# A change to a kernel

A Trainium2 kernel in Tile for eight cores. Each change is traced through the code before it is run; then its result is given, and at the end why.

## The inputs

From the reference program:

~~~python
D_MODEL = 1024
BATCH = 1
SEQ = 1024
DEPTH = 1
D_MIX = D_MODEL
D_A = D_MIX // 2
D_B = D_MIX - D_A
N_HEADS_A = 8
HEAD_DIM_A = D_A // N_HEADS_A
N_GROUPS_B = 8
GROUP_DIM_B = D_B // N_GROUPS_B
CHUNK = 128
CONV_WIDTH = 31
D_IN = 2 * D_A + 2 * D_B
D_FF = -(-8 * D_MODEL // (3 * 256)) * 256
N_MOD = 6
EPS = 1e-6
kernel_name = "hybrid_sgu_conformer_conv_adaln_block"
_drawn_inputs = setup_float32
def setup_float32(seed: int = 0) -> dict:
    key = jax.random.key(0)
    ks = jax.random.split(key, 24)
    f32 = jnp.float32
    nrm = lambda k, shape, s: jax.random.normal(k, shape, f32) * s
    L = DEPTH
    return {
        "x": jax.random.normal(ks[0], (BATCH, SEQ, D_MODEL), f32),
        "c": jax.random.normal(ks[1], (BATCH, D_MODEL), f32),
        "ada_w": nrm(ks[2], (L, D_MODEL, N_MOD * D_MODEL), D_MODEL ** -0.5),
        "ada_b": nrm(ks[3], (L, N_MOD * D_MODEL), 0.02),
        "norm1_g": 1.0 + nrm(ks[4], (L, D_MODEL), 0.05),
        "w_in": nrm(ks[5], (L, D_MODEL, D_IN), D_MODEL ** -0.5),
        "b_in": nrm(ks[6], (L, D_IN), 0.02),
        "a_ln_g": 1.0 + nrm(ks[7], (L, D_A), 0.05),
        "a_ln_b": nrm(ks[8], (L, D_A), 0.02),
        "a_spatial_w": nrm(ks[9], (L, N_HEADS_A, CHUNK, CHUNK), CHUNK ** -0.5),
        "a_spatial_b": 1.0 + nrm(ks[10], (L, N_HEADS_A, CHUNK), 0.1),
        "b_conv_w": nrm(ks[11], (L, CONV_WIDTH, D_B), CONV_WIDTH ** -0.5),
        "b_conv_b": nrm(ks[12], (L, D_B), 0.02),
        "b_gn_g": 1.0 + nrm(ks[13], (L, D_B), 0.05),
        "b_gn_b": nrm(ks[14], (L, D_B), 0.02),
        "out_norm_a_g": 1.0 + nrm(ks[15], (L, D_A), 0.05),
        "out_norm_b_g": 1.0 + nrm(ks[16], (L, D_B), 0.05),
        "w_out": nrm(ks[17], (L, D_MIX, D_MODEL), D_MIX ** -0.5),
        "norm2_g": 1.0 + nrm(ks[18], (L, D_MODEL), 0.05),
        "w_ffn_in": nrm(ks[19], (L, D_MODEL, 2 * D_FF), D_MODEL ** -0.5),
        "w_ffn_out": nrm(ks[20], (L, D_FF, D_MODEL), D_FF ** -0.5),
        "ada_f_w": nrm(ks[21], (D_MODEL, 2 * D_MODEL), D_MODEL ** -0.5),
        "ada_f_b": nrm(ks[22], (2 * D_MODEL,), 0.02),
        "norm_f_g": 1.0 + nrm(ks[23], (D_MODEL,), 0.05),
    }
def setup_float32(seed=0):
    import zlib
    import numpy as np
    out = dict(_drawn_inputs(seed))
    spreads = {}
    factors = {'b_in': 6.08,
     'a_ln_g': 5.605,
     'a_ln_b': 31.421,
     'b_conv_b': 6.118,
     'b_gn_g': 2.796,
     'b_gn_b': 8.0,
     'out_norm_a_g': 3.285,
     'out_norm_b_g': 3.325,
     'a_spatial_b': 3.05,
     'norm2_g': 4.228,
     'ada_f_b': 2.718}
    for name, (base, spread) in spreads.items():
        noise = np.random.default_rng([zlib.crc32(name.encode()), seed]).standard_normal(out[name].shape)
        drawn = base * np.exp(spread * noise) if base else spread * noise
        out[name] = __import__('jax').numpy.asarray(drawn.astype(out[name].dtype))
    for name, factor in factors.items():
        out[name] = (out[name] * factor).astype(out[name].dtype)
    return out
def setup_inputs():
    return {k: jnp.asarray(v).astype(jnp.bfloat16) for k, v in setup_float32(0).items()}
~~~

## The kernel

This version passes the check below.

~~~python
import numpy as np
import ml_dtypes
import concourse.bass as bass
import concourse.tile as tile
from concourse import mybir
from concourse.libnrt import get_dma_mask_from_physical, logical_to_physical_core_id, PhysicalAddress
from concourse.replica_groups import get_hbm_peer
BF = mybir.dt.bfloat16
F32 = mybir.dt.float32
ALU = mybir.AluOpType
ACT = mybir.ActivationFunctionType
EPS = 1e-6
ALL8 = ("core_a", "core_b", "hbm")
GRP = [list(range(8))]
def input_shard_spec():
    return {
        "c": (None, ALL8),
        "ada_w": (None, ALL8, None),
        "ada_f_w": (ALL8, None),
    }
def _pack(parts):
    off, o = {}, 0
    for n, a in parts:
        off[n] = (o, o + a.shape[1])
        o += a.shape[1]
    return np.concatenate([a for _, a in parts], 1).astype(ml_dtypes.bfloat16), off
def _consts():
    p = np.arange(128)
    ident = np.eye(128, dtype=np.float32)
    same = (p[:, None] // 64 == p[None, :] // 64).astype(np.float32)
    cm = ident - same / 64.0
    ones = np.ones((128, 128), np.float32)
    sel1 = np.zeros((128, 4), np.float32)
    for q in range(36):
        sel1[q, q % 4] = 1.0
    sel2 = np.zeros((128, 12), np.float32)
    for q in range(96):
        sel2[q, q % 12] = 1.0
    gm2 = np.zeros((128, 2), np.float32)
    gm2[0:64, 0] = 1.0 / 64
    gm2[64:128, 1] = 1.0 / 64
    a = _pack([("ident", ident), ("cm", cm), ("ones", ones), ("sel1", sel1), ("sel2", sel2), ("gm2", gm2)])
    bf = ml_dtypes.bfloat16
    blk = np.zeros((8, 512), np.float32)
    for h in range(8):
        blk[h, 64 * h:64 * h + 64] = 0.5
    return a, blk.astype(bf)
def kernel(tc: tile.TileContext, ins: dict, outs: list) -> None:
    E = mybir.EngineType
    with tc.manual_schedule(engines={E.PE, E.Activation, E.DVE, E.Pool, E.SP}):
        _body(tc, ins, outs)
def _body(tc, ins, outs):
    nc = tc.nc
    V, S, T, G, Y = nc.vector, nc.scalar, nc.tensor, nc.gpsimd, nc.sync
    (ca, coffa), blka = _consts()
    ctaba = nc.inline_tensor(ca)
    blktab = nc.inline_tensor(blka)
    hm = np.ones((8, 128), np.float32)
    hm[0, :] = 0.0
    hmtab = nc.inline_tensor(hm)
    SYNC = mybir.DependencyInfo(mybir.DependencyClass.Sync, mybir.DependencyReason.DATA)
    def gate(dma, ev):
        tc.add_manual_dep(dma.ins, ev.ins.name, SYNC, reason="load order")
    with tc.sbuf_pool(name="w", bufs=1) as wp, tc.sbuf_pool(name="s", bufs=1) as sp, \
            tc.sbuf_pool(name="rot", bufs=2) as rp, tc.psum_pool(name="ps", bufs=8) as pp:
        def ps(shape, dt=F32, name="ps"):
            return pp.tile(shape, dt, tag="ps", name=name)
        G1 = sp.tile([36, 512], BF, name="G1")
        G2a = sp.tile([96, 256], BF, name="G2a")
        G2b = sp.tile([96, 256], BF, name="G2b")
        h2p = sp.tile([128, 8, 128], BF, name="h2p")
        rcv = sp.tile([128, 1024], BF, name="rcv")
        every = wp.tile([128, 7, 1024], BF, name="every")
        with tc.collective(replica_groups=GRP, shared_outs=[G1[:], G2a[:], G2b[:], h2p[:], rcv[:], every[:]], sems=16, stream="a") as cc:
            _main(tc, ins, outs, cc, G1, G2a, G2b, h2p, rcv, every, locals())
def _main(tc, ins, outs, cc, G1, G2a, G2b, h2p, rcv, every, env):
    nc = tc.nc
    V, S, T, G, Y = nc.vector, nc.scalar, nc.tensor, nc.gpsimd, nc.sync
    wp, sp, rp, ps, gate = env["wp"], env["sp"], env["rp"], env["ps"], env["gate"]
    ctaba, blktab, hmtab, coffa = (env[n] for n in ("ctaba", "blktab", "hmtab", "coffa"))
    if True:
        ccol = sp.tile([128, 1], BF, name="ccol")
        Y.dma_start(out=ccol[:], in_=ins["c"][:, :].rearrange("o p -> p o"))
        xm = sp.tile([128, 1024], BF, name="xm", tag="xm")
        xh = sp.tile([32, 1024], BF, name="xh", tag="xh")
        pida = nc.scalar.partition_id()
        S.dma_start(out=xm[:], in_=ins["x"][0, bass.ds(pida * 128, 128), :])
        S.preload_act_table_set("sigmoid_and_others")
        csta = wp.tile([128, ctaba.shape[1]], BF, name="csta")
        G.dma_start(out=csta[:], in_=ctaba[:, :])
        cwr = sp.tile([128, 128], BF, name="cwr")
        ada1 = wp.tile([128, 2048], BF, name="ada1", tag="ada1")
        Y.dma_start(out=ada1[:, 0:1024], in_=ins["ada_w"][0, :, 0:1024])
        Y.dma_start(out=ada1[:, 1024:2048], in_=ins["ada_w"][0, :, 1024:2048])
        pid = nc.sync.partition_id()
        hs = nc.sync.snap((pid * 128 + 992) % 1024)
        Y.dma_start(out=xh[:], in_=ins["x"][0, bass.ds(hs, 32), :])
        Y.dma_start(out=cwr[0:124, :], in_=ins["b_conv_w"][0].rearrange("k (j i) -> (k j) i", i=128))
        Y.dma_start(out=cwr[124:128, :], in_=ins["b_conv_b"][0].rearrange("(j i) -> j i", i=128))
        def cs(n):
            a, b = coffa[n]
            return csta[:, a:b]
        ident = cs("ident")
        vr = sp.tile([24, 128], BF, name="vr")
        hmk = sp.tile([128, 1], F32, name="hmk")
        G.dma_start(out=vr[0:8, :], in_=ins["norm1_g"][0].rearrange("(r i) -> r i", i=128))
        G.dma_start(out=vr[8:24, :], in_=ins["b_in"][0].rearrange("(r i) -> r i", i=128))
        G.dma_start(out=G1[32:36, :], in_=ins["ada_b"][0, 0:2048].rearrange("(p f) -> p f", f=512))
        pidg = nc.gpsimd.partition_id()
        G.dma_start(out=hmk[:], in_=hmtab[bass.ds(pidg, 1), :].rearrange("o p -> p o"))
        vec = {"norm1_g": 0, "b_in": 8}
        vec2 = {"norm2_g": 0, "b_gn_b": 8, "out_norm_b_g": 12, "b_gn_g": 16}
        w_in = wp.tile([128, 8, 2048], BF, name="w_in", tag="w_in")
        wi = ins["w_in"][0].rearrange("(k p) n -> p k n", p=128)
        def ld_win(a, b):
            return Y.dma_start(out=w_in[:, :, a:b], in_=wi[:, :, a:b])
        ld_win(1536, 1792)
        binr = sp.tile([1, 1024], BF, name="binr", tag="binr")
        Y.dma_start(out=binr[:], in_=ins["b_in"][0:1, 0:1024])
        warm = sp.tile([128, 512], BF, name="warm", tag="cvs")
        V.memset(warm[:], 0.0)
        pwm = ps([128, 512], name="pwm")
        for _ in range(7):
            T.matmul(pwm[:], warm[:, 0:128], warm[:], start=True, stop=True)
        def keep_warm(n):
            pw_ = ps([128, 384], name="pw_")
            for _ in range(n):
                T.matmul(pw_[:], ident, csta[:, 0:384], start=True, stop=True)
        mh = sp.tile([128, 2], F32, name="mh")
        V.memset(mh[:], -0.5)
        ss2 = sp.tile([128, 3], F32, name="ss2")
        ss3 = sp.tile([128, 4], F32, name="ss3")
        V.memset(ss2[:], EPS)
        V.memset(ss3[:], EPS)
        ssx = sp.tile([128, 3], F32, name="ssx")
        ssh = sp.tile([32, 3], F32, name="ssh")
        V.memset(ssx[:], EPS)
        V.memset(ssh[:], EPS)
        S1 = sp.tile([128, 16], BF, name="S1")
        V.memset(S1[:], 0.0)
        sgc = sp.tile([128, 1], F32, name="sgc")
        S.activation(sgc[:], ccol[:], ACT.Sigmoid)
        V.tensor_tensor(S1[:, 0:16:5], ccol[:].to_broadcast([128, 4]), sgc[:].to_broadcast([128, 4]), ALU.mult)
        pc1 = ps([4, 512], name="pc1")
        for j in range(4):
            evp = T.matmul(pc1[:], S1[:, 4 * j:4 * j + 4], ada1[:, 512 * j:512 * j + 512], start=j == 0, stop=j == 3)
        def fin_rsq(ssa, ssb, scale, eps, name):
            P = ssa.shape[0]
            t = sp.tile([P, 1], F32, name=name + "_t")
            V.tensor_scalar(t[:], ssa, scale, eps, ALU.mult, ALU.add)
            if ssb is not None:
                V.scalar_tensor_tensor(t[:], ssb, scale, t[:], ALU.mult, ALU.add)
            r = sp.tile([P, 1], F32, name=name + "_r")
            G.tensor_tensor(r[:], t[:], mh[0:P, 0:1], ALU.pow)
            return r
        junk = sp.tile([128, 1024], BF, name="junk")
        junk2 = sp.tile([32, 1024], BF, name="junk2", tag="x2")
        def sq_sum(eng, o, i_, acc):
            if eng is S:
                S.activation(o, i_, ACT.Square, scale=1.0 / 32, accum_out=acc)
            else:
                V.scalar_tensor_tensor(o, i_, 1.0 / 1024, i_, ALU.mult, ALU.mult, accum_out=acc)
        def rstd(ss, name):
            P = ss.shape[0]
            t = sp.tile([P, 1], F32, name=name + "_t")
            V.tensor_reduce(t[:], ss[:], mybir.AxisListType.X, ALU.add)
            r = sp.tile([P, 1], F32, name=name)
            G.tensor_tensor(r[:], t[:], mh[0:P, 0:1], ALU.pow)
            return r
        sq_sum(S, junk[:, 0:384], xm[:, 0:384], ssx[:, 0:1])
        sq_sum(V, junk[:, 384:1024], xm[:, 384:1024], ssx[:, 1:2])
        rx = rstd(ssx, "rx")
        mine1 = sp.tile([4, 512], BF, name="mine1")
        ev1 = S.activation(mine1[:], pc1[:], ACT.Copy)
        inc = cc.remote_dma_broadcast_einops(G1[0:32, :], mine1[:], remote_sem=cc.sems[0], repeat="R p f -> S (R p) f")
        cc.wait_inc(cc.sems[0], inc, acquire=[G1[:]])
        sq_sum(S, junk2[:, 0:384], xh[:, 0:384], ssh[:, 0:1])
        sq_sum(V, junk2[:, 384:1024], xh[:, 384:1024], ssh[:, 1:2])
        rxh = rstd(ssh, "rxh")
        dx = sp.tile([128, 128], BF, name="dx")
        V.tensor_scalar(dx[:], ident, rx[:], None, ALU.mult)
        pv = ps([128, 24], BF, name="pv")
        T.transpose(pv[:], vr[:], ident[0:24, 0:24])
        vc = sp.tile([128, 24], F32, name="vc")
        S.activation(vc[:], pv[:], ACT.Copy)
        cw2 = sp.tile([128, 3, 32, 2], BF, name="cw2")
        cw3 = sp.tile([128, 32], F32, name="cw3")
        cdg = wp.tile([128, 4, 32, 128], BF, name="cdg", tag="big")
        cmb = cs("cm").rearrange("p (c d) -> p c d", d=2).unsqueeze(1).to_broadcast([128, 16, 64, 2])
        def build_cdg(j, h):
            n = 16 - h
            V.tensor_tensor(cdg[:, j, 16 * h:16 * h + n, :].rearrange("p k (c d) -> p k c d", d=2), cmb[:, 0:n],
                            cw2[:, j, 16 * h:16 * h + n, :].unsqueeze(2).to_broadcast([128, n, 64, 2]), ALU.mult)
        def build_cdg3(a, b):
            for k in range(a, b):
                S.activation(cdg[:, 3, k, :], cs("cm"), ACT.Copy, scale=cw3[:, k:k + 1])
        keep_warm(6)
        px = []
        pts = [ps([128, 2, 160], name="px") for _ in range(4)]
        for k in range(8):
            px.append(pts[k // 2][:, k % 2, :])
        pcc = ps([128, 4, 4], name="pcc")
        for b in range(4):
            T.matmul(pcc[:, b, :], G1[:, 128 * b:128 * b + 128], cs("sel1")[0:36, :], start=True, stop=True)
        A1 = sp.tile([128, 8], F32, name="A1")
        B1 = sp.tile([128, 8], F32, name="B1")
        V.scalar_tensor_tensor(A1[:].rearrange("p (q b) -> p q b", q=2), pcc[:, :, 2:4].rearrange("p b q -> p q b"), 1.0,
                               vc[:, 0:8].rearrange("p (q b) -> p q b", q=2), ALU.add, ALU.mult)
        V.tensor_copy(B1[:].rearrange("p (q b) -> p q b", q=2), pcc[:, :, 0:2].rearrange("p b q -> p q b"))
        dxh = sp.tile([32, 32], BF, name="dxh")
        V.tensor_scalar(dxh[:], ident[0:32, 0:32], rxh[:], None, ALU.mult)
        for k in range(8):
            T.matmul(px[k][:, 32:160], xm[:, 128 * k:128 * k + 128], dx[:], start=True, stop=True)
        for k in range(8):
            T.matmul(px[k][:, 0:32], xh[:, 128 * k:128 * k + 128], dxh[:], start=True, stop=True)
        pcw = ps([128, 128], BF, name="pcw")
        T.transpose(pcw[:], cwr[:], ident)
        def col(n, i):
            return vc[:, vec[n] + i:vec[n] + i + 1]
        vr2 = sp.tile([76, 128], BF, name="vr2")
        gate(ld_win(1024, 1280), ev1)
        ld_win(1792, 2048)
        Y.dma_start(out=vr2[0:8, :], in_=ins["norm2_g"][0].rearrange("(r i) -> r i", i=128))
        Y.dma_start(out=vr2[8:12, :], in_=ins["b_gn_b"][0].rearrange("(r i) -> r i", i=128))
        ld_win(1280, 1536)
        Y.dma_start(out=vr2[12:16, :], in_=ins["out_norm_b_g"][0].rearrange("(r i) -> r i", i=128))
        Y.dma_start(out=vr2[16:20, :], in_=ins["b_gn_g"][0].rearrange("(r i) -> r i", i=128))
        for a in (0, 4):
            Y.dma_start(out=w_in[:, a:a + 4, 512:1024], in_=wi[:, a:a + 4, 512:1024])
        Y.dma_start(out=vr2[20:52, :], in_=ins["ada_b"][0, 2048:6144].rearrange("(r i) -> r i", i=128))
        Y.dma_start(out=vr2[52:68, :], in_=ins["ada_f_b"][:].rearrange("(r i) -> r i", i=128))
        ld_win(0, 512)
        Y.dma_start(out=vr2[68:76, :], in_=ins["norm_f_g"][:].rearrange("(r i) -> r i", i=128))
        ada2 = wp.tile([128, 6144], BF, name="ada2", tag="ada2")
        w_out = wp.tile([128, 8, 1024], BF, name="w_out")
        wod = ins["w_out"][0].rearrange("(k p) n -> p k n", p=128)
        h1 = sp.tile([128, 8, 160], BF, name="h1", tag="h1")
        korder = (0, 2, 1, 3, 4, 6, 5, 7)
        for k in korder:
            if k in (2, 3, 6, 7):
                S.activation(h1[:, k, :], px[k], ACT.Identity, bias=B1[:, k:k + 1], scale=A1[:, k:k + 1])
            else:
                evh1 = V.tensor_scalar(h1[:, k, :], px[k], A1[:, k:k + 1], B1[:, k:k + 1], ALU.mult, ALU.add)
        for e in range(2):
            V.tensor_copy(cw2[:, :, :, e], pcw[:].rearrange("p (k j) -> p j k", j=4)[:, 0:3, :])
        V.tensor_copy(cw3[:], pcw[:, 3:128:4])
        bcol = sp.tile([128, 4], BF, name="bcol")
        V.tensor_copy(bcol[:], pcw[:, 124:128])
        lng = sp.tile([128, 512], BF, name="lng")
        G.dma_start(out=lng[:], in_=ins["a_ln_g"][0:1, :].partition_broadcast(128))
        lnb = sp.tile([128, 512], BF, name="lnb")
        G.dma_start(out=lnb[:], in_=ins["a_ln_b"][0:1, :].partition_broadcast(128))
        sbt = sp.tile([8, 128], BF, name="sbt")
        G.dma_start(out=sbt[:], in_=ins["a_spatial_b"][0])
        blk = sp.tile([8, 512], BF, name="blk")
        G.dma_start(out=blk[:], in_=blktab[:, :])
        gab = sp.tile([128, 512], BF, name="gab")
        G.dma_start(out=gab[:], in_=ins["out_norm_a_g"][0:1, :].partition_broadcast(128))
        yT = sp.tile([128, 4, 160], BF, name="yT")
        pgs = {}
        for j, part in ((0, 1), (1, 1), (0, 0), (1, 0), (2, 1), (3, 1), (2, 0), (3, 0)):
            if part:
                if j == 0:
                    for i in range(2):
                        pgs[i] = (ps([128, 160], name="pgg"), rp.tile([128, 160], BF, name="sg"))
                    for k in korder:
                        for i in range(2):
                            T.matmul(pgs[i][0][:], w_in[:, k, 1536 + 128 * i:1664 + 128 * i], h1[:, k, :], start=k == 0, stop=k == 7)
                elif j > 1:
                    pgs[j] = (ps([128, 160], name="pgg"), rp.tile([128, 160], BF, name="sg"))
                    for k in korder:
                        T.matmul(pgs[j][0][:], w_in[:, k, 1536 + 128 * j:1664 + 128 * j], h1[:, k, :], start=k == 0, stop=k == 7)
                pg, sg = pgs[j]
                S.activation(sg[:], pg[:], ACT.Sigmoid, bias=col("b_in", 12 + j))
                build_cdg3(4 * j, 4 * j + 4)
                build_cdg(j // 2, j % 2)
            else:
                pv_ = ps([128, 160], name="pgv")
                for k in korder:
                    T.matmul(pv_[:], w_in[:, k, 1024 + 128 * j:1152 + 128 * j], h1[:, k, :], start=k == 0, stop=k == 7)
                V.scalar_tensor_tensor(yT[:, j, :], pv_[:], col("b_in", 8 + j), pgs[j][1][:], ALU.add, ALU.mult)
                ev_ = V.tensor_scalar(yT[:, j, 0:32], yT[:, j, 0:32], hmk[:], None, ALU.mult)
                if j == 0:
                    evy = ev_
        pcv = {}
        cvs = sp.tile([128, 4, 128], BF, name="cvs", tag="cvs")
        sq = sp.tile([128, 4, 128], BF, name="sq")
        yz = sp.tile([128, 4, 128], BF, name="yz")
        yb = sp.tile([128, 4, 128], BF, name="yb")
        ybg = sp.tile([128, 4, 128], BF, name="ybg")
        ysb = sp.tile([128, 4, 128], BF, name="ysb")
        rsj = sp.tile([128, 4, 2], F32, name="rsj")
        vej = sp.tile([128, 4, 2], F32, name="vej")
        gst = sp.tile([128, 4, 128], BF, name="gst")
        def conv(j, a, b):
            if a == 0:
                pcv[j] = ps([128, 128], name="pcv")
            for k in range(a, b):
                T.matmul(pcv[j][:], cdg[:, j, k, :], yT[:, j, k + 2:k + 130], start=k == 0, stop=k == 30)
        def gn_sq(j):
            S.activation(sq[:, j, :], pcv[j][:], ACT.Square, bias=cbc[:, j:j + 1])
            V.tensor_scalar(cvs[:, j, :], pcv[j][:], cbc[:, j:j + 1], None, ALU.add)
        def gn_var(j):
            pvar = ps([128, 2], name="pvar")
            T.matmul(pvar[:], sq[:, j, :], cs("gm2"), start=True, stop=True)
            V.tensor_scalar(vej[:, j, :], pvar[:], EPS, None, ALU.add)
            G.tensor_tensor(rsj[:, j, :], vej[:, j, :], mh[:], ALU.pow)
        def gn_stat(j):
            V.tensor_copy(gst[:, j, :].rearrange("p (g i) -> p g i", g=2), rsj[:, j, :].unsqueeze(2).to_broadcast([128, 2, 64]))
        def gn_pex(j):
            pex = ps([128, 128], name="pex")
            T.matmul(pex[:], gst[:, j, :], ident, start=True, stop=True)
            return pex
        def gn_silu(j, pex):
            if pex is not None:
                V.scalar_tensor_tensor(yz[:, j, :], pex[:], col2("b_gn_g", j), cvs[:, j, :], ALU.mult, ALU.mult)
            sg2 = sp.tile([128, 128], BF, name="sg2_%d" % j)
            S.activation(sg2[:], yz[:, j, :], ACT.Sigmoid, bias=col2("b_gn_b", j))
            V.scalar_tensor_tensor(yb[:, j, :], yz[:, j, :], col2("b_gn_b", j), sg2[:], ALU.add, ALU.mult)
            V.tensor_scalar(ybg[:, j, :], yb[:, j, :], col2("out_norm_b_g", j), None, ALU.mult)
        gate(Y.dma_start(out=ada2[:, 0:3072], in_=ins["ada_w"][0, :, 2048:5120]), evy)
        ws = sp.tile([128, 8, 128], BF, name="ws", tag="ws")
        Y.dma_start(out=ws[:], in_=ins["a_spatial_w"][0].rearrange("h (q i) s -> (h q) i s", i=8))
        Y.dma_start(out=ada2[:, 3072:4096], in_=ins["ada_w"][0, :, 5120:6144])
        Y.dma_start(out=ada2[:, 4096:6144], in_=ins["ada_f_w"][:, :])
        Y.dma_start(out=w_out[:, 4:6, :], in_=wod[:, 4:6, :])
        pcb = ps([128, 4], name="pcb")
        T.matmul(pcb[:], cs("cm"), bcol[:], start=True, stop=True)
        cbc = sp.tile([128, 4], F32, name="cbc")
        V.tensor_copy(cbc[:], pcb[:])
        conv(0, 0, 31)
        build_cdg3(16, 20)
        gn_sq(0)
        build_cdg3(20, 24)
        pvv = ps([128, 512], name="pvv")
        for k in range(8):
            T.matmul(pvv[:], h1[:, k, 32:160], w_in[:, k, 512:1024], start=k == 0, stop=False)
        T.matmul(pvv[:], cs("ones")[0:1, :], binr[:, 512:1024], start=False, stop=True)
        RS2 = float(0.5 ** 0.5)
        er = sp.tile([128, 512], BF, name="er", tag="er")
        S.activation(er[:], pvv[:], ACT.Erf, scale=RS2)
        build_cdg3(24, 28)
        v2 = sp.tile([128, 512], F32, name="v2", tag="v2")
        V.scalar_tensor_tensor(v2[:], er[:], 1.0, pvv[:], ALU.add, ALU.mult)
        st = sp.tile([128, 6], F32, name="st")
        V.bn_stats(st[:], v2[:])
        mv = sp.tile([128, 2], F32, name="mv")
        V.bn_aggr(mv[:], st[:])
        rv = fin_rsq(mv[:, 1:2], None, 1.0, 4 * EPS, "rv")
        gn_var(0)
        build_cdg(2, 0)
        conv(1, 0, 31)
        gn_stat(0)
        gn_sq(1)
        build_cdg3(28, 31)
        pu = ps([128, 512], name="pu")
        for k in range(8):
            T.matmul(pu[:], h1[:, k, 32:160], w_in[:, k, 0:512], start=k == 0, stop=False)
        T.matmul(pu[:], cs("ones")[0:1, :], binr[:, 0:512], start=False, stop=True)
        eu = sp.tile([128, 512], BF, name="eu", tag="eu")
        S.activation(eu[:], pu[:], ACT.Erf, scale=RS2)
        gn_var(1)
        pv2 = ps([128, 76], BF, name="pv2")
        T.transpose(pv2[:], vr2[:], ident[0:76, 0:76])
        vc2 = sp.tile([128, 76], F32, name="vc2")
        V.tensor_copy(vc2[:], pv2[:])
        def col2(n, i):
            return vc2[:, vec2[n] + i:vec2[n] + i + 1]
        bia8 = sp.tile([128, 48], F32, name="bia8")
        def gemv(b0):
            pc = ps([128, 24], name="pc2")
            for b in range(24):
                T.matmul(pc[:, b:b + 1], ada2[:, 128 * (b0 + b):128 * (b0 + b) + 128], S1[:, 0:1], start=True, stop=True)
            return pc
        def gemv_send(mcol, dst, sem):
            pmt = ps([12, 2, 128], BF, name="pmt")
            for a in range(2):
                T.transpose(pmt[:, a, :], mcol[:, 12 * a:12 * a + 12], ident)
            mine = sp.tile([12, 256], BF, name="mine_c")
            ev = S.activation(mine[:], pmt[:].rearrange("p a f -> p (a f)"), ACT.Copy)
            inc = cc.remote_dma_broadcast_einops(dst[:], mine[:], remote_sem=sem, repeat="R p f -> S (R p) f")
            cc.wait_inc(sem, inc, acquire=[dst[:]])
            return ev
        def row_bc(out, g, b):
            T.matmul(out, cs("sel2")[0:96, b % 12:b % 12 + 1].to_broadcast([96, 128]), g[:, 128 * (b // 12):128 * (b // 12) + 128], start=True, stop=True)
        V.tensor_scalar(bia8[:, 0:40], vc2[:, 20:60], 0.125, None, ALU.mult)
        V.tensor_scalar(bia8[:, 40:48], vc2[:, 60:68], 1.0, 0.125, ALU.add, ALU.mult)
        pc2 = gemv(0)
        vh = sp.tile([128, 512], BF, name="vh", tag="er")
        V.tensor_scalar(vh[:], v2[:], mv[:, 0:1], rv[:], ALU.subtract, ALU.mult)
        mcol = sp.tile([128, 24], BF, name="mcol")
        V.tensor_tensor(mcol[:], pc2[:], bia8[:, 0:24], ALU.add)
        build_cdg(2, 1)
        vl = sp.tile([128, 512], BF, name="vl", tag="vl")
        V.tensor_tensor(vl[:], vh[:], lng[:], ALU.mult)
        V.tensor_tensor(vl[:], vl[:], lnb[:], ALU.add)
        pw = ps([128, 8, 128], BF, name="pw")
        for b in range(8):
            T.transpose(pw[:, b, :], ws[:, b, :], ident)
        ev2 = gemv_send(mcol, G2a, cc.sems[1])
        gate(Y.dma_start(out=w_out[:, 6:8, :], in_=wod[:, 6:8, :]), ev2)
        for a in (0, 2):
            Y.dma_start(out=w_out[:, a:a + 2, :], in_=wod[:, a:a + 2, :])
        wT = sp.tile([128, 8, 128], BF, name="wT", tag="wT")
        S.activation(wT[:].rearrange("p h (q i) -> p h q i", i=8), pw[:].rearrange("p i (h q) -> p h q i", h=8), ACT.Copy, scale=0.5)
        G.affine_select(wT[:], wT[:], [[0, 8], [1, 128]], ALU.is_ge, 0.0, base=0, channel_multiplier=-1)
        gn_stat(1)
        pex0 = gn_pex(0)
        V.scalar_tensor_tensor(yz[:, 0, :], pex0[:], col2("b_gn_g", 0), cvs[:, 0, :], ALU.mult, ALU.mult)
        sg20 = sp.tile([128, 128], BF, name="sg2_0")
        S.activation(sg20[:], yz[:, 0, :], ACT.Sigmoid, bias=col2("b_gn_b", 0))
        u2 = sp.tile([128, 512], BF, name="u2", tag="u2")
        V.scalar_tensor_tensor(u2[:], eu[:], 1.0, pu[:], ALU.add, ALU.mult)
        V.scalar_tensor_tensor(yb[:, 0, :], yz[:, 0, :], col2("b_gn_b", 0), sg20[:], ALU.add, ALU.mult)
        conv(2, 0, 31)
        gn_sq(2)
        S.activation(ysb[:, 0, :], yb[:, 0, :], ACT.Square)
        pm = ps([128, 512], name="pm")
        T.matmul(pm[:], sbt[:], blk[:], start=True, stop=False)
        for h in range(8):
            oo = pm[:, 64 * h:64 * h + 64]
            T.matmul(oo, wT[:, h, :], vl[:, 64 * h:64 * h + 64], start=False, stop=h == 7)
        pex1 = gn_pex(1)
        gn_var(2)
        pc3 = gemv(24)
        ya = sp.tile([128, 512], BF, name="ya", tag="ya")
        V.tensor_tensor(ya[:], pm[:], u2[:], ALU.mult)
        ssa = sp.tile([128, 1], F32, name="ssa")
        S.activation(junk[:, 0:512], ya[:], ACT.Square, accum_out=ssa[:])
        mcol3 = sp.tile([128, 24], BF, name="mcol3")
        t8 = sp.tile([128, 8], F32, name="t8")
        V.tensor_tensor(mcol3[:, 0:16], pc3[:, 0:16], bia8[:, 24:40], ALU.add)
        V.tensor_tensor(t8[:], pc3[:, 16:24], bia8[:, 40:48], ALU.add)
        V.tensor_tensor(mcol3[:, 16:24], t8[:], vc2[:, 68:76], ALU.mult)
        V.tensor_scalar(ybg[:, 0, :], yb[:, 0, :], col2("out_norm_b_g", 0), None, ALU.mult)
        V.scalar_tensor_tensor(yz[:, 1, :], pex1[:], col2("b_gn_g", 1), cvs[:, 1, :], ALU.mult, ALU.mult)
        sg2 = sp.tile([128, 128], BF, name="sg2_1")
        S.activation(sg2[:], yz[:, 1, :], ACT.Sigmoid, bias=col2("b_gn_b", 1))
        gn_stat(2)
        ra = fin_rsq(ssa[:], None, 1.0 / 512, EPS, "ra")
        conv(3, 0, 8)
        g1b = sp.tile([128, 1024], BF, name="g1b", tag="g1b")
        pbc1 = [ps([128, 512], name="pbc") for _ in range(2)]
        for hf in (1, 0):
            for b in range(4):
                row_bc(pbc1[hf][:, 128 * b:128 * b + 128], G2a, 4 * hf + b)
        pcc2 = ps([128, 16], name="pcc2")
        T.matmul(pcc2[:, 0:4], G2a[:, 0:128], cs("sel2")[0:96, 8:12], start=True, stop=True)
        T.matmul(pcc2[:, 4:16], G2a[:, 128:256], cs("sel2")[0:96, 0:12], start=True, stop=True)
        ev3 = gemv_send(mcol3, G2b, cc.sems[2])
        for hf in (1, 0):
            S.activation(g1b[:, 512 * hf:512 * hf + 512], pbc1[hf][:], ACT.Copy)
        half = nc.sync.snap((pid % 2) * 1408)
        halfu = nc.sync.snap((pid % 2) * 1408 + 2816)
        wg = wp.tile([128, 8, 1408], BF, name="wg")
        wu = wp.tile([128, 8, 1408], BF, name="wu", tag="w_in")
        wfd = ins["w_ffn_in"][0]
        def ld_ffn(a, b, ev=None):
            g_ = Y.dma_start(out=wg[:, :, a:b], in_=wfd[:, bass.ds(half + a, b - a)].rearrange("(k p) n -> p k n", p=128))
            u_ = Y.dma_start(out=wu[:, :, a:b], in_=wfd[:, bass.ds(halfu + a, b - a)].rearrange("(k p) n -> p k n", p=128))
            if ev is not None:
                gate(u_, ev)
            return g_
        ld_ffn(0, 256, ev3)
        ld_ffn(256, 512)
        yag = sp.tile([128, 512], BF, name="yag", tag="yag")
        V.tensor_tensor(yag[:], ya[:], gab[:], ALU.mult)
        dra = sp.tile([128, 128], BF, name="dra")
        V.tensor_scalar(dra[:], ident, ra[:], None, ALU.mult)
        A2 = sp.tile([128, 8], F32, name="A2")
        B2 = sp.tile([128, 8], F32, name="B2")
        V.scalar_tensor_tensor(A2[:], pcc2[:, 8:16], 1.0, vc2[:, 0:8], ALU.add, ALU.mult)
        V.tensor_copy(B2[:], pcc2[:, 0:8])
        zz = sp.tile([128, 8, 130], BF, name="zz")
        V.tensor_copy(zz[:, :, 128], B2[:])
        V.scalar_tensor_tensor(yb[:, 1, :], yz[:, 1, :], col2("b_gn_b", 1), sg2[:], ALU.add, ALU.mult)
        V.tensor_scalar(ybg[:, 1, :], yb[:, 1, :], col2("out_norm_b_g", 1), None, ALU.mult)
        pex2 = gn_pex(2)
        V.scalar_tensor_tensor(yz[:, 2, :], pex2[:], col2("b_gn_g", 2), cvs[:, 2, :], ALU.mult, ALU.mult)
        conv(3, 8, 19)
        def sc_g1(eng, j, hf):
            a, b = 512 * (hf[0]), 512 * (hf[-1] + 1)
            eng.tensor_tensor(w_out[:, 4 + j, a:b], w_out[:, 4 + j, a:b], g1b[:, a:b], ALU.mult)
        sc_g1(G, 2, (1,))
        sc_g1(G, 3, (0,))
        sc_g1(V, 0, (0, 1))
        pya = ps([128, 4, 128], name="pya")
        for j in range(4):
            T.matmul(pya[:, j, :], yag[:, 128 * j:128 * j + 128], dra[:], start=True, stop=True)
        yaT = sp.tile([128, 4, 128], BF, name="yaT", tag="ya")
        S.activation(yaT[:].rearrange("p a b -> p (a b)"), pya[:].rearrange("p a b -> p (a b)"), ACT.Copy)
        S.activation(ysb[:, 1, :], yb[:, 1, :], ACT.Square)
        gn_silu(2, None)
        conv(3, 19, 31)
        gn_sq(3)
        S.activation(ysb[:, 2, :], yb[:, 2, :], ACT.Square)
        pa = [ps([128, 512], name="pa") for _ in range(2)]
        def pa_mm(n, a, b):
            for j in range(a, b):
                T.matmul(pa[n][:], yaT[:, j, :], w_out[:, j, 512 * n:512 * n + 512], start=j == 0, stop=j == 3)
        pa_mm(0, 0, 2)
        gn_var(3)
        pa_mm(0, 2, 4)
        pa_mm(1, 0, 4)
        sc_g1(V, 1, (0, 1))
        sc_g1(G, 3, (1,))
        gn_stat(3)
        xg = sp.tile([128, 1024], BF, name="xg", tag="xg")
        S.activation(xg[:, 0:512], pa[0][:], ACT.Copy)
        sc_g1(V, 2, (0,))
        bc = {nm: sp.tile([128, 1024], BF, name="bc_" + nm, tag=tg) for nm, tg in (("g2", "ws"), ("shf", "wT"), ("scf", "v2"))}
        pbcs = {}
        def bc_mm(nm, hf):
            i = 2 * ("g2", "shf", "scf").index(nm) + hf
            pbcs[nm, hf] = ps([128, 512], name="pbc")
            for b in range(4):
                row_bc(pbcs[nm, hf][:, 128 * b:128 * b + 128], G2b, 4 * i + b)
        def bc_evac(nm, hf):
            S.activation(bc[nm][:, 512 * hf:512 * hf + 512], pbcs[nm, hf][:], ACT.Copy)
        bc_mm("scf", 0)
        pex = gn_pex(3)
        pb = [ps([128, 512], name="pb") for _ in range(2)]
        def pb_mm(j, n):
            T.matmul(pb[n][:], ybg[:, j, :], w_out[:, 4 + j, 512 * n:512 * n + 512], start=j == 0, stop=j == 3)
        for j in range(3):
            for n in range(2):
                pb_mm(j, n)
        S.activation(xg[:, 512:1024], pa[1][:], ACT.Copy)
        V.scalar_tensor_tensor(yz[:, 3, :], pex[:], col2("b_gn_g", 3), cvs[:, 3, :], ALU.mult, ALU.mult)
        sg2 = sp.tile([128, 128], BF, name="sg2_3")
        S.activation(sg2[:], yz[:, 3, :], ACT.Sigmoid, bias=col2("b_gn_b", 3))
        V.tensor_tensor(xg[:, 0:512], xg[:, 0:512], g1b[:, 0:512], ALU.mult)
        V.scalar_tensor_tensor(yb[:, 3, :], yz[:, 3, :], col2("b_gn_b", 3), sg2[:], ALU.add, ALU.mult)
        V.tensor_scalar(ybg[:, 3, :], yb[:, 3, :], col2("out_norm_b_g", 3), None, ALU.mult)
        bc_evac("scf", 0)
        S.activation(ysb[:, 3, :], yb[:, 3, :], ACT.Square)
        pssb = ps([128, 2], name="pssb")
        for j in range(4):
            T.matmul(pssb[:, 0:1], ysb[:, j, :], cs("ones")[:, 0:1], start=j == 0, stop=j == 3)
        for n in range(2):
            pb_mm(3, n)
        bc_mm("scf", 1)
        V.tensor_tensor(xg[:, 0:512], xg[:, 0:512], xm[:, 0:512], ALU.add)
        rb = fin_rsq(pssb[:, 0:1], None, 1.0 / 512, EPS, "rb")
        V.tensor_tensor(xg[:, 512:1024], xg[:, 512:1024], g1b[:, 512:1024], ALU.mult)
        V.tensor_tensor(xg[:, 512:1024], xg[:, 512:1024], xm[:, 512:1024], ALU.add)
        ld_ffn(512, 768)
        ld_ffn(768, 1024)
        x2 = sp.tile([128, 1024], BF, name="x2", tag="x2")
        t2e = sp.tile([128, 2], F32, name="t2e")
        t1 = rp.tile([128, 512], BF, name="t1", tag="t1")
        S.activation(t1[:], pb[1][:], ACT.Copy, scale=rb[:])
        bc_evac("scf", 1)
        V.scalar_tensor_tensor(x2[:, 0:512], pb[0][:], rb[:], xg[:, 0:512], ALU.mult, ALU.add)
        S.activation(junk[:, 0:512], x2[:, 0:512], ACT.Square, scale=1.0 / 32, accum_out=ss2[:, 0:1])
        V.tensor_tensor(x2[:, 512:1024], t1[:], xg[:, 512:1024], ALU.add)
        bc_mm("g2", 0)
        bc_mm("g2", 1)
        keep_warm(1)
        pt2 = []
        def x2_tr(t):
            pt2.append(ps([128, 4, 128], name="pt2"))
            for i in range(4):
                T.matmul(pt2[t][:, i, :], x2[:, 512 * t + 128 * i:512 * t + 128 * i + 128], ident, start=True, stop=True)
        x2_tr(0)
        bc_mm("shf", 0)
        x2_tr(1)
        bc_mm("shf", 1)
        for a in (0, 2):
            V.tensor_tensor(zz[:, a:a + 2, 0:128], pt2[0][:, a:a + 2, :], A2[:, a:a + 2].unsqueeze(2).to_broadcast([128, 2, 128]), ALU.mult)
        for k in range(4, 8):
            S.activation(zz[:, k, 0:128], pt2[1][:, k - 4, :], ACT.Copy, scale=A2[:, k:k + 1])
        V.scalar_tensor_tensor(junk[:, 512:1024], x2[:, 512:1024], 1.0 / 1024, x2[:, 512:1024], ALU.mult, ALU.mult, accum_out=ss2[:, 1:2])
        V.tensor_reduce(t2e[:, 0:1], ss2[:], mybir.AxisListType.X, ALU.add)
        r2 = sp.tile([128, 1], F32, name="r2")
        G.tensor_tensor(r2[:], t2e[:, 0:1], mh[:, 0:1], ALU.pow)
        d2 = sp.tile([128, 128], BF, name="d2")
        V.tensor_scalar(d2[:], ident, r2[:], None, ALU.mult)
        pz = {}
        def z_mm(f0):
            for f in (f0, f0 + 1):
                pz[f] = ps([128, 2, 129], name="pz")
            for k in range(8):
                for f in (f0, f0 + 1):
                    for t in range(2):
                        T.matmul(pz[f][:, t, :], (wg, wu)[t][:, k, 128 * f:128 * f + 128], zz[:, k, 0:129],
                                 start=k == 0 and t == 0, stop=k == 7 and t == 1)
                if (f0, k) == (0, 6):
                    T.matmul(pr2[:], cs("ones"), d2[:], start=True, stop=True)
        pr2 = ps([128, 128], name="pr2")
        z_mm(0)
        R2b = sp.tile([128, 128], BF, name="R2b")
        V.tensor_copy(R2b[:], pr2[:])
        z_mm(2)
        evh = []
        h2 = sp.tile([128, 8, 128], BF, name="h2", tag="xh")
        for a in (0, 4):
            V.tensor_tensor(h2[:, a:a + 4, :], zz[:, a:a + 4, 0:128], R2b[:].unsqueeze(1).to_broadcast([128, 4, 128]), ALU.mult)
        for a in (0, 4):
            evh.append(V.tensor_tensor(h2[:, a:a + 4, :], h2[:, a:a + 4, :], B2[:, a:a + 4].unsqueeze(2).to_broadcast([128, 4, 128]), ALU.add))
        for nm in ("g2", "shf"):
            for hf in range(2):
                bc_evac(nm, hf)
        for arm in tc.SwitchCoreId([mybir.EngineType.Pool], n=128):
            peer = get_hbm_peer(arm.pa)
            cc.remote_dma(h2p[:].rearrange("p a b -> p (a b)"), h2[:].rearrange("p a b -> p (a b)"),
                          remote_sem=cc.sems[3], pid=peer.peer_pid, routing_id=peer.peer_routing_id, dma_engine_mask=peer.peer_dma_mask)
        cc.wait_inc(cc.sems[3], 16, acquire=[h2p[:]])
        wfo = wp.tile([128, 11, 1024], BF, name="wfo", tag="big")
        wfo_d = ins["w_ffn_out"][0]
        for a, b in ((0, 2), (2, 5), (5, 8), (8, 11)):
            if a == 2:
                gate(ld_ffn(1024, 1408), evh[1])
            Y.dma_start(out=wfo[:, a:b, :], in_=wfo_d[bass.ds(half + 128 * a, 128 * (b - a)), :].rearrange("(f p) n -> p f n", p=128))
        hT = wp.tile([128, 11, 4, 64], BF, name="hT", tag="ada2")
        bz = sp.tile([128, 4, 2], F32, name="bz")
        def z_fin(f):
            V.tensor_copy(bz[:, f, :], pz[f][:, :, 128])
            tz = rp.tile([128, 2, 128], F32, name="tz")
            V.tensor_tensor(tz[:], pz[f][:, :, 0:128], R2b[:].unsqueeze(1).to_broadcast([128, 2, 128]), ALU.mult)
            sf = rp.tile([128, 256], BF, name="sf")
            S.activation(sf[:, 0:128], tz[:, 0, :], ACT.Sigmoid, bias=bz[:, f, 0:1])
            return tz, sf
        def z_out(f, tz, sf):
            gf = rp.tile([128, 256], BF, name="gf")
            V.scalar_tensor_tensor(gf[:, 0:128], tz[:, 0, :], bz[:, f, 0:1], sf[:, 0:128], ALU.add, ALU.mult)
            V.scalar_tensor_tensor(hT[:, f, 0:4:3, :], tz[:, 1, :].rearrange("p (s q) -> p s q", s=2), bz[:, f, 1:2],
                                   gf[:, 0:128].rearrange("p (s q) -> p s q", s=2), ALU.add, ALU.mult)
        def z_finish():
            zs = {}
            for f in range(5):
                if f < 4:
                    zs[f] = z_fin(f)
                if f:
                    z_out(f - 1, *zs[f - 1])
        def ffn_in(hsrc, q, nq, after=None, fs=(0, 11)):
            fb, n1 = 4 // nq, 64 * nq
            for bi, f0 in enumerate(range(fs[0], fs[1], fb)):
                wd = min(fb, fs[1] - f0)
                pf = ps([128, 2, fb, n1], name="pf")
                for t in range(2):
                    for b in range(wd):
                        f = f0 + b
                        for k in range(8):
                            T.matmul(pf[:, t, b, :], (wg, wu)[t][:, k, 128 * f:128 * f + 128], hsrc(k), start=k == 0, stop=k == 7)
                n = n1 * wd
                pg_ = pf[:, 0].rearrange("p a b -> p (a b)")[:, 0:n]
                pu_ = pf[:, 1].rearrange("p a b -> p (a b)")[:, 0:n]
                sf = rp.tile([128, 256], BF, name="sf")
                S.activation(sf[:, 0:n], pg_, ACT.Sigmoid)
                gf = rp.tile([128, 256], BF, name="gf")
                V.tensor_tensor(gf[:, 0:n], pg_, sf[:, 0:n], ALU.mult)
                V.tensor_tensor(hT[:, f0:f0 + wd, q, :], pu_.rearrange("p (b s q) -> p b s q", s=nq, q=64),
                                gf[:, 0:n].rearrange("p (b s q) -> p b s q", s=nq, q=64), ALU.mult)
                if after is not None:
                    after(bi)
        z_finish()
        for fs in ((4, 8), (8, 11)):
            ffn_in(lambda k: h2[:, k, :], slice(0, 4, 3), 2, fs=fs)
            ffn_in(lambda k: h2p[:, k, 0:64], slice(1, 2), 1, fs=(0, 8) if fs[0] == 4 else fs)
        x3 = sp.tile([128, 1024], BF, name="x3", tag="xm")
        x3s = sp.tile([128, 1024], BF, name="x3s", tag="g1b")
        t3e = sp.tile([128, 1], F32, name="t3e")
        r3 = sp.tile([128, 1], F32, name="r3")
        of = sp.tile([128, 1024], BF, name="of", tag="xg")
        t5 = sp.tile([128, 1024], BF, name="t5", tag="t5")
        ot = outs[0][0].rearrange("(r p) f -> p r f", p=128)
        E = mybir.EngineType
        rows = (slice(0, 64), slice(64, 128))
        def set_mm(s, a, b, sem):
            own, par = rows[s], rows[1 - s]
            po = ps([128, b - a], name="po")
            for f in range(11):
                T.matmul(po[:], hT[:, f, 2 * s:2 * s + 2, :].rearrange("p a b -> p (a b)"), wfo[:, f, a:b], start=f == 0, stop=f == 10)
            t3 = sp.tile([128, b - a], BF, name="t3_%d_%d" % (s, a))
            V.tensor_tensor(t3[:], po[:], bc["g2"][:, a:b], ALU.mult)
            for arm in tc.SwitchCoreId([E.Pool], n=128):
                peer = get_hbm_peer(arm.pa)
                cc.remote_dma(rcv[own, a:b], t3[par, :], remote_sem=sem, pid=peer.peer_pid, routing_id=peer.peer_routing_id,
                              dma_engine_mask=peer.peer_dma_mask)
            cc.wait_inc(sem, 16, acquire=[rcv[own, a:b]])
            return t3
        def set_res(s, a, b, t3):
            V.tensor_tensor(x3[rows[s], a:b], t3[rows[s], :], x2[rows[s], a:b], ALU.add)
        def set_add(s, a, b):
            own = rows[s]
            V.tensor_tensor(x3[own, a:b], x3[own, a:b], rcv[own, a:b], ALU.add)
        def set_sq(eng, s, a, b, i):
            own = rows[s]
            if eng is S:
                S.activation(junk[own, a:b], x3[own, a:b], ACT.Square, scale=1.0 / 32, accum_out=ss3[own, i:i + 1])
            else:
                V.scalar_tensor_tensor(junk[own, a:b], x3[own, a:b], 1.0 / 1024, x3[own, a:b], ALU.mult, ALU.mult, accum_out=ss3[own, i:i + 1])
        def set_sum(s):
            own = rows[s]
            V.tensor_reduce(t3e[own, :], ss3[own, :], mybir.AxisListType.X, ALU.add)
        def set_scf(eng, s, a, b):
            own = rows[s]
            eng.tensor_tensor(x3s[own, a:b], x3[own, a:b], bc["scf"][own, a:b], ALU.mult)
        def set_rstd(s):
            own = rows[s]
            G.tensor_tensor(r3[own, :], t3e[own, :], mh[own, 0:1], ALU.pow)
        def out_scale(eng, s, a, b):
            own = rows[s]
            if eng is S:
                S.activation(t5[own, a:b], x3s[own, a:b], ACT.Copy, scale=r3[own, :])
            else:
                eng.tensor_scalar(t5[own, a:b], x3s[own, a:b], r3[own, :], None, ALU.mult)
        def out_fused(eng, s, a, b):
            own = rows[s]
            eng.scalar_tensor_tensor(of[own, a:b], x3s[own, a:b], r3[own, :], bc["shf"][own, a:b], ALU.mult, ALU.add)
        def out_add(eng, s, a, b):
            own = rows[s]
            eng.tensor_tensor(of[own, a:b], t5[own, a:b], bc["shf"][own, a:b], ALU.add)
        def gather(s, groups, sems):
            own = rows[s]
            for arm in tc.SwitchCoreId([E.Pool, E.SP] if s == 0 else [E.Pool, E.SP, E.Activation], n=512):
                rank = arm.logical % 8
                me = int(arm) % 128
                phys = [logical_to_physical_core_id(arm.logical - rank + r, arm.node_id_4) for r in range(8)]
                if rank == 0:
                    (S if s else Y).dma_start(out=ot[own, 0, :], in_=of[own, :])
                    for g, sem in zip(groups, sems):
                        eng = S if s and g[0] % 2 == 0 else Y
                        sl = slice(g[0], g[-1] + 1, g[1] - g[0] if len(g) > 1 else 1)
                        slots = slice(g[0] - 1, g[-1], sl.step)
                        cc.wait_inc(sem, sum(get_dma_mask_from_physical(phys[r], me).bit_count() for r in g), acquire=[every[own, slots, :]])
                        eng.dma_start(out=ot[own, sl, :], in_=every[own, slots, :])
                else:
                    (sem,) = [sm_ for g, sm_ in zip(groups, sems) if rank in g]
                    dst = PhysicalAddress.from_phys(phys[0], node_id=arm.node_id_4)
                    cc.remote_dma(every[own, rank - 1, :], of[own, :], remote_sem=sem, pid=dst.pnc, routing_id=dst.rid,
                                  dma_engine_mask=get_dma_mask_from_physical(me, phys[0]))
        sm = cc.sems[4:]
        t00 = set_mm(0, 0, 512, sm[0])
        set_res(0, 0, 512, t00)
        t01 = set_mm(0, 512, 1024, sm[1])
        set_res(0, 512, 1024, t01)
        set_add(0, 0, 512)
        set_sq(S, 0, 0, 512, 0)
        set_scf(V, 0, 0, 512)
        def finish0(bi):
            if bi == 0:
                set_add(0, 512, 1024)
                set_sq(S, 0, 512, 768, 1)
                set_sq(V, 0, 768, 1024, 2)
                set_scf(V, 0, 512, 1024)
                set_sum(0)
                set_rstd(0)
            elif bi == 1:
                out_scale(S, 0, 0, 512)
                out_scale(S, 0, 512, 1024)
                out_add(V, 0, 0, 512)
                out_add(V, 0, 512, 1024)
                gather(0, [[1, 2], [4, 5, 6], [3, 7]], sm[5:8])
        ffn_in(lambda k: h2p[:, k, 64:128], slice(2, 3), 1, finish0)
        t10 = set_mm(1, 0, 512, sm[2])
        set_res(1, 0, 512, t10)
        t1a = set_mm(1, 512, 896, sm[3])
        set_add(1, 0, 512)
        set_sq(S, 1, 0, 512, 0)
        t1b = set_mm(1, 896, 1024, sm[4])
        set_res(1, 512, 896, t1a)
        set_res(1, 896, 1024, t1b)
        set_scf(V, 1, 0, 512)
        set_add(1, 512, 896)
        set_sq(S, 1, 512, 896, 1)
        set_add(1, 896, 1024)
        set_sq(V, 1, 896, 1024, 2)
        set_sum(1)
        set_rstd(1)
        set_scf(V, 1, 512, 1024)
        out_scale(S, 1, 832, 1024)
        out_fused(V, 1, 0, 640)
        out_add(G, 1, 832, 1024)
        out_scale(S, 1, 640, 832)
        out_add(V, 1, 640, 832)
        gather(1, [[1, 3], [2, 4], [5, 7], [6]], sm[8:12])
~~~

## The check

Each version is built for the chip and then run in the instruction-level simulator with its race detector on. The run must end, and the outputs must be finite and agree with the reference within bounds. A version can fail by a data race, a semaphore race, a deadlock, NaN or inf, wrong values, a read of memory that it has not written, or a refusal by the build. The simulator fills memory that was never written with NaN and refuses most reads of bytes that still belong to an earlier tile. Tile gives a tile its slot at its first write; tiles of one tag take their slots in the order in which the code first writes them, while other ready work may be reordered; a deadlock over slots is found when the kernel is built. The race detector takes semaphore waits and drains, with what follows from them, as order. Queue order serves between TensorE's matmuls and transposes, except in the row-tile case below; on another engine it does not order a compute instruction's write after an earlier compute instruction's read, whatever the distance. It also counts as data races, when nothing orders them, two engines on one PSUM bank and 32-partition quadrant, reads included; two matmuls from different row tiles of one tiling mode into one bank and quadrant; and two Pool instructions in which different Q7 cores both read or both write the same 16 partitions, the cores being counted from each operand's start partition. A wait on an engine's compute instruction covers its earlier compute instructions. Most reads of SBUF or PSUM bytes last written under another tensor's name are refused, padding included.

## Change 1, to the kernel above

~~~diff
--- before.py
+++ after.py
@@ -762,13 +762,15 @@
         t1b = set_mm(1, 896, 1024, sm[4])
         set_res(1, 512, 896, t1a)
         set_res(1, 896, 1024, t1b)
-        set_scf(V, 1, 0, 512)
         set_add(1, 512, 896)
         set_sq(S, 1, 512, 896, 1)
+        e01 = sp.tile([128, 2], F32, name="e01")
+        V.tensor_scalar(e01[rows[1], 0:1], ss3[rows[1], 0:1], EPS, None, ALU.add)
+        set_scf(V, 1, 0, 512)
         set_add(1, 896, 1024)
         set_sq(V, 1, 896, 1024, 2)
-        set_sum(1)
-        set_rstd(1)
+        G.tensor_tensor(e01[rows[1], 1:2], e01[rows[1], 0:1], ss3[rows[1], 1:2], ALU.add)
+        G.tensor_scalar(r3[rows[1], :], ss3[rows[1], 2:3], e01[rows[1], 1:2], -0.5, ALU.add, ALU.pow)
         set_scf(V, 1, 512, 1024)
         out_scale(S, 1, 832, 1024)
         out_fused(V, 1, 0, 640)
~~~

### Trace

1. The diff has one hunk in the second-half tail (`rows[1]`, partitions 64–127).
   - `set_scf(V, 1, 0, 512)` moves below `set_sq(S, 1, 512, 896, 1)`.
   - A new tile `e01` [128, 2] F32 appears in pool `sp` with its own tag. A DVE add writes its column 0.
   - `set_sum(1)` and `set_rstd(1)` are replaced by a Pool add into column 1 and a Pool `tensor_scalar` into `r3`.
   - PSUM, DMAs, collective semaphores and loops are untouched.

2. Arithmetic. The old path reduced four columns of `ss3`. Columns 0, 1 and 2 come from `accum_out`, and column 3 holds EPS from `V.memset(ss3[:], EPS)`. Then `G.tensor_tensor(r3..., t3e..., mh..., ALU.pow)` raised the sum to -0.5. The new path gives e01[0] = s0 + EPS, then e01[1] = s0 + EPS + s1, then r3 = (s2 + e01[1])^-0.5. Does EPS enter exactly once? On this path column 3 is no longer read and EPS is the immediate, so once. Only fp32 rounding order changes.

3. Coverage of the squares: 0:512 goes to column 0, 512:896 to column 1, 896:1024 to column 2. That is 512 + 384 + 128 = 1024. Each is scaled by 1/1024, ACT through the square of 1/32. The mean is complete.

4. First reads of the new name. `V.tensor_scalar(e01[rows[1], 0:1], ...)` writes rows 64–127 of column 0, and the Pool add reads exactly those bytes. The Pool add writes column 1, and the last operation reads column 1 at the same rows. Rows 0–63 of `e01` are unwritten; does anything read them? Every use carries `rows[1]`, so no NaN enters.

5. Are reads of `ss3` early? Column 0 is written by `set_sq(S, 1, 0, 512, 0)`, traced before the new DVE add. Column 1 is written by the ACT square just above it, before the Pool add. Column 2 is written by `set_sq(V, 1, 896, 1024, 2)`, traced before the Pool `tensor_scalar`. Each is a traced read-after-write, from which Tile derives a semaphore. ACT writing column 1 while DVE reads column 0 touches different bytes.

6. The new Pool-to-Pool pair passes `e01[..., 1:2]` as a pointer scalar. The Trainium skill's GPSIMD page warns that consecutive Pool instructions do not synchronise different Q7 cores. Here input, scalar and output all start at partition 64, so core-to-partition assignment agrees in both instructions. Tile also records the dependency on the tile, `manual_schedule` fixing order rather than dropping semaphores. No two cores write the same 16 partitions of `e01` or `r3`.

7. Operand legality. Everything is in SBUF and fp32, so the Pool engine meets no PSUM operand. `tensor_scalar` takes one [64, 1] pointer and one fp32 immediate. `ALU.pow` already runs on Pool in `tensor_tensor`; the Trainium skill does not list the ALU operations of Pool `tensor_scalar`, and no printed line forbids it. The operand order is (in add scalar1) pow scalar2, as intended.

8. The moved `set_scf` reads x3[64:128, 0:512], finished by `set_add(1, 0, 512)`, and writes `x3s` in the same rows. Its readers `out_fused` (columns 0:640) follow it still. ACT's square only reads x3. No consumer overtakes it.

9. Can a cycle form? DVE's added operation waits for the ACT square of column 0, which waits for `set_add(1, 0, 512)`, earlier on DVE. Pool waits for the ACT square of column 1, which waits for `set_add(1, 512, 896)`, also earlier. The Pool send instructions of `set_mm` precede these in Pool order, and `out_add(G, ...)` and `gather` follow. All arrows point backward.

10. Removed waits. `set_sum(1)` ordered DVE behind the ACT squares. `out_scale(S...)` and `out_fused(V...)` read `r3` and therefore wait on the Pool write, which itself waits for every square. `t3e` keeps its rows 0–63 use.

11. Space, with 32-byte padding: `w` 136,000; shared `s` tiles 6,144; the remaining `s` tiles 57,024; `rot` 6,784; sum 205,952 bytes. `e01` adds 32, giving 205,984 against about 212,992, which fits.

12. Weighing: no fault was found. The riskiest access is Pool's pointer read of `e01[rows[1], 1:2]` straight after its Pool write; it is closed by the tracked dependency and the equal start partition 64. The version is expected to pass, with residual doubt on Pool `tensor_scalar` with `pow`.

Verdict before the run: it passes the check (chance of passing: 87 in 100).

### Result

The version was refused by the build.

~~~text
AssertionError: tensor_scalar on nc.gpsimd: op0=add and op1=pow must each be one of bypass, add, subtract, mult, max, min, is_equal, is_gt, is_ge, is_le, is_lt, the Pool engine's TENSOR_SCALAR op set (neuron-cc: NCC_IXCG966 "Instruction engine check failed (Pool)"; a bit-vector op pair is a Vector-engine-only form there, NCC_IBIR766). not_equal and the bit-vector ops run on nc.vector.tensor_scalar; divide, pow, mod and abs_max on neither engine's tensor_scalar
~~~

## Trying a fix

The message says that a Pool `tensor_scalar` takes `op0` and `op1` only from a list running from bypass to is_lt. `add` is on it and `pow` is not, and the message excludes `pow` from either engine's `tensor_scalar`. The line at fault is the change's `G.tensor_scalar(r3[rows[1], :], ..., -0.5, ALU.add, ALU.pow)`. Step 7 carried the `pow` of `tensor_tensor` over to this other instruction. A repair has to add column 2 to `e01` and raise the sum to -0.5 in an allowed form. Moving it to DVE would be refused too. A Pool `tensor_tensor` add into `t3e[rows[1], :]`, then `set_rstd(1)`, supplies both and keeps the early partial sums. Every other printed `pow` is a Pool `tensor_tensor`; the DVE `tensor_scalar` on `e01` uses only `add`.

~~~diff
--- before.py
+++ after.py
@@ -771,5 +771,6 @@
         set_sq(V, 1, 896, 1024, 2)
         G.tensor_tensor(e01[rows[1], 1:2], e01[rows[1], 0:1], ss3[rows[1], 1:2], ALU.add)
-        G.tensor_scalar(r3[rows[1], :], ss3[rows[1], 2:3], e01[rows[1], 1:2], -0.5, ALU.add, ALU.pow)
+        G.tensor_tensor(t3e[rows[1], :], ss3[rows[1], 2:3], e01[rows[1], 1:2], ALU.add)
+        set_rstd(1)
         set_scf(V, 1, 512, 1024)
         out_scale(S, 1, 832, 1024)
~~~

Both replacement instructions are Pool `tensor_tensor` forms, with `add` and `pow` already used so in the passing kernel. The sum is s0 + EPS + s1 + s2, and `mh` supplies -0.5. All operands start at partition 64, so each Q7 core reads what it wrote, and Tile tracks the two added Pool dependencies. No tile is added; the total stays 205,984 bytes. The remaining risk is a race in the reordered tail that the refusal hid, which looks small. Chance of passing: 92 in 100.

The patched version passed the check.

The run confirms the legal form and shows no race in the reordered tail; the patched version was not run on a chip. The patch cures the fault. It keeps the early sums and the moved `set_scf`, and gives up the fused add and power: Pool now runs three small instructions where the change had two. The last add could also run on DVE into `t3e[rows[1], :]`, ahead of `set_rstd(1)`; no run tried that.

## Why change 1 failed

Which operations Pool's `tensor_scalar` may compute is fixed for that instruction, whatever Pool's `tensor_tensor` takes, and the build asserts it before anything runs. The rule comes from the message. Before the change `set_rstd` protected these lines: it takes the exponent from `mh` through `G.tensor_tensor`, a form that the passing kernel builds. Values, semaphores and tile space play no part in the refusal.

On a chip. The build refuses this version, so no program exists and nothing reaches a chip.

The trace in hindsight. Step 7 went wrong. It wrote "`ALU.pow` already runs on Pool in `tensor_tensor`" and then "no printed line forbids it", closing an operand check on the absence of a rule. Step 12 kept this as residual doubt and still forecast a pass.

The printed code held a hint. `mh` is a tile filled by `V.memset(mh[:], -0.5)` as the exponent of the powers in `fin_rsq`, `rstd`, `gn_var`, `set_rstd` and the line that writes `r2`, although an immediate would be shorter. That makes the immediate form suspect without proving it refused.

Step 11's figures recount correctly: 136,000 for `w`, 6,144 and 57,024 for `s`, and 6,784 for `rot` make 205,952; the refusal does not turn on them. Steps 2 and 3 recount correctly too: EPS enters once, and 512 + 384 + 128 = 1024. The failing version was never run, so its orderings in steps 5 to 10 were not tested as they stood. The patched version keeps the moved `set_scf`, the DVE add and the first Pool add, and it passed.

To carry over. When a change moves an ALU operation into another instruction, as pow from Pool `tensor_tensor` to Pool `tensor_scalar`, check that the operation is in the new instruction's own set; use elsewhere on the same engine does not show it.
